# A change to a kernel

A Trainium2 kernel in raw Bass. Each change is traced through the code before it is run; then its result is given, and at the end why.

## The inputs

From the reference program:

~~~python
D_MODEL = 1024
BATCH = 1
SEQ = 1024
DEPTH = 1
DEC_BATCH = 8
DEC_SEQ = 8
PAST_LEN = 8192
PAGE_SIZE = 128
N_META = 16
H_R = 8
HD_R = 64
C_R = H_R * HD_R
D_W_LORA = 64
D_A_LORA = 64
D_G_LORA = 128
P_R = 3 * C_R + D_W_LORA + D_A_LORA + D_G_LORA
LNX_EPS = 64e-5
H_A = 8
H_KV = 4
HD_A = 64
C_A = H_A * HD_A
C_KV = H_KV * HD_A
H_IDX = 8
D_IDX = 64
TOPK_MAX = 256
P_A = C_A + 2 * C_KV + H_IDX * D_IDX + H_IDX + D_IDX
ROPE_THETA = 500000.0
ROT_FRAC = 4
Q_BLOCK = 128
P_G = 2 * D_MODEL
N_IN = P_R + P_A + P_G
D_FF = ((8 * D_MODEL // 3 + 127) // 128) * 128
CONV_W = 3
RMS_EPS = 1e-6
kernel_name = 'hybrid_rwkv7_dsa_step'
~~~

The reference program's inputs, by name, type and shape:

~~~text
x_prompt: float32 [1, 1024, 1024]
x_sample: float32 [8, 8, 1024]
cache_k: float32 [1, 640, 128, 4, 64]
cache_v: float32 [1, 640, 128, 4, 64]
cache_kidx: float32 [1, 640, 128, 64]
state_rwkv: float32 [1, 8, 8, 64, 64]
state_rwkv_shift: float32 [1, 8, 1792]
state_ffn_conv: float32 [1, 8, 2, 2816]
page_table: int32 [8, 64]
meta_tokens: float32 [16, 1024]
norm1_g: float32 [1, 1024]
w_in: float32 [1, 1024, 5448]
rwkv_mu: float32 [1, 1792]
rwkv_w0: float32 [1, 512]
rwkv_w_w2: float32 [1, 64, 512]
rwkv_a0: float32 [1, 512]
rwkv_w_a2: float32 [1, 64, 512]
rwkv_w_g2: float32 [1, 128, 512]
rwkv_k_k: float32 [1, 512]
rwkv_k_a: float32 [1, 512]
rwkv_r_k: float32 [1, 8, 64]
rwkv_lnx_g: float32 [1, 512]
rwkv_lnx_b: float32 [1, 512]
w_br_rwkv: float32 [1, 512, 1024]
w_br_attn: float32 [1, 512, 1024]
w_out: float32 [1, 1024, 1024]
norm2_g: float32 [1, 1024]
w_up: float32 [1, 1024, 5632]
conv_w: float32 [1, 3, 2816]
conv_b: float32 [1, 2816]
w_down: float32 [1, 2816, 1024]
final_norm_g: float32 [1024]
~~~

## The kernel

This version passes the check below. Parts that the changes do not touch are left out, as marked.

~~~python
import concourse.bass as bass
from concourse import mybir
from contextlib import ExitStack
F32 = mybir.dt.float32
I32 = mybir.dt.int32
U32 = mybir.dt.uint32
ALU = mybir.AluOpType
ACT = mybir.ActivationFunctionType
AX = mybir.AxisListType
D = 1024
KD = D // 128
N_META, SEQ = 16, 1024
TP = N_META + SEQ
# ... lines 14 to 27 left out
def project_attention(nc, I, xT, ident, T, k_out, v_out, ki_out, S):
# ... lines 29 to 31 left out
    with ExitStack() as sc:
# ... lines 33 to 36 left out
        ss = sc.enter_context(nc.sbuf_tensor("pa_ss", [128, NB], F32))
        rs = sc.enter_context(nc.sbuf_tensor("pa_rs", [128, NB], F32))
        mhalf = sc.enter_context(nc.sbuf_tensor("pa_mhalf", [128, 1], F32))
        ones = sc.enter_context(nc.sbuf_tensor("pa_ones", [128, 128], F32))
# ... lines 41 to 49 left out
        written, loaded, w_in, x_in = (
            [nc.alloc_semaphore(name=f"pa_{n}{i}") for i in range(k)]
            for n, k in (("written", 2), ("loaded", 3), ("w_in", 5), ("x_in", 3)))
        (g_in, ident_in, cs_in, gained, summed, rooted, gemm_done, copied, roped, turned, stored, spread,
         levelled) = (
            nc.alloc_semaphore(name=f"pa_{n}")
            for n in ("g_in", "ident_in", "cs_in", "gained", "summed", "rooted", "gemm_done", "copied", "roped",
                      "turned", "stored", "spread", "levelled"))
        with nc.Block() as block:
# ... lines 59 to 103 left out
            def _(pe):
                def turn(b):
# ... lines 106 to 119 left out
                    pe.transpose(PT[:, 10, 0:n], KID[0:n, b % 2, :], ident[0:n, 0:n]).then_inc(turned, 1)
                    if b >= 1:
                        pe.wait_ge(levelled, b)
                    pe.matmul(PR[:, 0:n], ones[0:n, :], diag[0:n, b % 2, 0:n], start=True,
                              stop=True).then_inc(spread, 1)
                for b, (r, n) in enumerate(BLOCKS):
                    for c in range(4):
                        if b >= 1:
                            pe.wait_ge(copied, 4 * (b - 1) + c + 1)
# ... lines 129 to 143 left out
            def _(act):
                def square(b):
                    r, n = BLOCKS[b]
                    act.wait_ge(loaded[b % 3], 16 * (b // 3 + 1))
                    act.activation(junk[0:n, :], X[0:n, b % 3, :], ACT.Square,
                                   accum_out=ss[0:n, b:b + 1]).then_inc(summed, 1)
                    act.drain()
                def store(b):
                    r, n = BLOCKS[b]
                    act.wait_ge(turned, b + 1)
# ... lines 154 to 158 left out
                for b, (r, n) in enumerate(BLOCKS):
                    act.wait_ge(rooted, b + 1)
                    if b >= 2:
                        act.wait_ge(turned, b - 1)
                        act.wait_ge(written[b % 2], 48 * (b // 2))
                    for c in range(4):
                        act.wait_ge(gemm_done, 4 * b + c + 1)
                        act.activation(H[0:n, b % 2, NC4 * c:NC4 * c + NC4], PG[0:n, c, 0:NC4],
                                       ACT.Copy, scale=rs[0:n, b:b + 1]).then_inc(copied, 1)
# ... lines 168 to 173 left out
            def _(dve):
# ... lines 175 to 179 left out
                def rope(b):
                    r, n = BLOCKS[b]
                    dve.wait_ge(copied, 4 * b + 4)
# ... lines 183 to 191 left out
                    dve.tensor_tensor(x2, t[0:n, 2], t[0:n, 3], ALU.add)
                    dve.drain()
                    if b >= 2:
                        dve.wait_ge(spread, b - 1)
# ... lines 196 to 202 left out
                def level(b):
                    r, n = BLOCKS[b]
                    dve.wait_ge(spread, b + 1)
# ... lines 206 to 228 left out
        in_offset=bass.IndirectOffsetOnAxis(ap=E["idx"][:, b:b + 1], axis=0)
    ).then_inc(kx_in[b % 2], 16)
CH = 64
COLS = [(0, 368), (368, 368), (736, 368)]
def prompt_and_project(nc, I, S, E, T, xT, KX, kx_in, ya_out, ya_dram, PM_dram, shift_out, gates, ident):
    QB = [(i, min(128, TP - 128 * i), min(128 * (i + 1), TP)) for i in (8, 7, 6, 5, 4, 3, 2, 1, 0)]
# ... lines 235 to 240 stand in the diff
        sc.enter_context(nc.cleanup_on_exit())
        def sb(name, shape, dt=F32):
            return sc.enter_context(nc.sbuf_tensor(f"dp_{name}", shape, dt))
        NR = 6
        RL = sb("RL", [128, NR, 512])
        SCORE = sb("SCORE", [128, sum(x for _, _, x in QB)])
        EQ, CUM, ones = (sb(n, [128, TP]) for n in ("EQ", "CUM", "ones"))
        bits, trial, step = (sb(n, [128, NS], I32) for n in ("bits", "trial", "step"))
        count, over, room = (sb(n, [128, NS]) for n in ("count", "over", "room"))
        P = sb("P", [128, 4, TP])
        PTS = sb("PTS", [128, 2, 9, 128])
        peak, npeak, den = (sb(n, [128, 4]) for n in ("peak", "npeak", "den"))
        YB = sb("YB", [128, 2, 4, 128])
# ... lines 254 to 259 stand in the diff
        mu, rest = sb("mu", [128, NT]), sb("rest", [128, NT])
        sh = sb("sh", [128, NT, NSEQ])
        SH = sb("SH", [128, NT, 1 + NSEQ])
        PS = sc.enter_context(nc.psum_tensor("dp_PS", [128, 8, 512], F32))
        PTB = [PS[:, x].rearrange("p (e n) -> p e n", e=4) for x in (4, 6)]
# ... lines 265 to 273 stand in the diff
        groups = lambda m: [(t, min(4, -(-m // 128) - t)) for t in range(0, -(-m // 128), 4)]
        NQ = len(QB)
        HEADS = [(0, None)] + [(j, h) for j in range(1, NQ) for h in range(8)]
        NH = len(HEADS)
        size = lambda u: (QB[HEADS[u][0]][2], 128 if u == 0 else QB[HEADS[u][0]][1])
        pieces = lambda j: [(c, w, h) for c, w in chunks(QB[j][2]) for h in (range(8) if j else (None,))]
        ORDER = [SEL[1], SEL[0]] + SEL[2:]
        dots0 = {j: sum(len(pieces(x)) for x in ORDER[:ORDER.index(j)]) for j in SEL}
        first_col = [sum(x for _, _, x in QB[:j]) for j in range(NQ)]
        all_pieces = [(j, p) for j in ORDER for p in range(len(pieces(j)))]
        tile0 = [sum(len(groups(size(v)[0])) for v in range(u)) for u in range(NH + 1)]
        teams = [[0]] + [[u, u + 1] for u in range(1, NH, 2)]
        NTEAM = len(teams)
        small = lambda x: size(teams[x][0])[0] <= 512
        EVERY = 20
# ... lines 289 to 295 stand in the diff
        def scores_of(u):
            m = size(u)[0]
            if u == 0:
                return PS[:, 0:3].rearrange("p b n -> p (b n)")
            if m <= 512:
                return PS[:, (u - 1) % 4]
            return PS[:, 2 * ((u - 1) % 2):2 * ((u - 1) % 2) + 2].rearrange("p b n -> p (b n)")
        with nc.Block() as block:
            @block.sync
            def _(sp):
                def load(p):
                    if p >= 2:
                        sp.wait_ge(product, 6 * (p - 1))
                    sp.dma_start(W[:, p % 2], I["w_rw"][:, p]).then_inc(w_in[p % 2], 16)
                def sends(u):
# ... lines 311 to 313 left out
                    if j == 2 and t >= NT:
                        sp.wait_ge(copied, u + 1)
                        sp.dma_start(gates[t - NT], PX[:, t % 2, 0:R]).then_inc(gate_out[t % 2], 16)
                    if j == 2 and t < NT:
                        sp.wait_ge(mixed, t + 1)
                        sp.dma_start(PM_dram[t], PMT[:, t % 2]).then_inc(pm_out[t % 2], 16)
                        if t == NT - 1:
                            sp.dma_start(shift_out, SH[:, :, :]).then_inc(sent, 16)
                def send_rows(j):
                    i, n, m = QB[j]
                    sp.wait_ge(placed, j + 1)
                    sp.dma_start(ya_dram[:, :, 128 * i:128 * i + n], YB[:, j % 2, :, 0:n]).then_inc(ya_out[j % 2], 16)
# ... lines 326 to 331 stand in the diff
                for dst, src in ((E["pt"], I["pt_half"]), (E["half"], I["half"]), (E["sel"], I["sel"])):
                    sp.dma_start(dst[...], src).then_inc(early_in, 16)
                for name, tile in (("qT", T["QT"]), ("kT", T["KT"])):
                    sp.dma_start(S[name], tile[:, :, TP:R]).then_inc(spilled[1], 16)
                wi = S["wi"].rearrange("(p s q) h -> s h q p", s=2, q=8)
                sp.wait_ge(spilled[0], 16)
                for s in range(2):
                    for h in range(8):
                        sp.dma_start(E["wcol"][64 * s + 8 * h:64 * s + 8 * h + 8, :], wi[s, h],
                                     allow_slow_non_contiguous=True).then_inc(early_in, 16)
                for v in range(AHEAD):
                    sends(v)
                for x, team in enumerate(teams):
# ... lines 345 to 355 left out
                sp.wait_ge(sent, 16)
                sp.wait_ge(indexed, 1)
            @block.tensor
            def _(pe):
                def unit(f, first=0, end=KD):
                    t, j = f // 3, f % 3
                    if first == 0 and f % 6 == 0:
                        pe.wait_ge(w_in[t // 2 % 2], 16 * (t // 4 + 1))
                    if first == 0 and f >= 2:
                        pe.wait_ge(copied, f - 1 if f < AHEAD else f)
                    c, w = COLS[j]
                    for k in range(first, end):
                        last = pe.matmul(bank(f)[:, 0:w], W[:, t // 2 % 2, k, 128 * (t % 2):128 * (t % 2) + 128],
                                         xT[:, k, c:c + w], start=k == 0, stop=k == KD - 1)
                    if end == KD:
                        last.then_inc(product, 1)
                def dot(j, p):
                    i, n, m = QB[j]
                    c, w, h = pieces(j)[p]
                    dots = dots0[j] + p
                    if dots >= 4:
                        pe.wait_ge(rectified, dots - 3)
                    if h is None:
                        pe.matmul(PS[:, dots % 4, 0:w], QIZ[:, :], T["KIT"][:, c:c + w],
                                  start=True, stop=True).then_inc(dotted, 1)
                        return
# ... lines 382 to 387 stand in the diff
                    pe.wait_ge(rectified, dots + 1)
                    pe.wait_ge(turned, 2)
                    if p == 2:
                        pe.wait_ge(weighted, dots0[0] + 1)
                    pe.matmul(PS[0:16, (5, 7)[p % 2], 0:w], WZ[:, :], RL[:, dots % NR, 0:w],
                              start=True, stop=True).then_inc(gathered, 1)
                def scores(x):
# ... lines 395 to 397 left out
                    if x == 0:
                        pe.wait_ge(padded, 1)
                        for c, w in chunks(m):
                            for kv in range(2):
                                last = pe.matmul(PS[:, c // 512, 0:w], QZ[:, kv, :], T["KT"][:, kv, c:c + w],
# ... lines 403 to 426 left out
                def values(team):
                    j, first = HEADS[team[0]]
                    m, n = size(team[0])
                    pe.wait_ge(untiled, tile0[team[-1] + 1])
                    if first == 0:
                        pe.wait_ge(placed, j)
                    for t in range(-(-m // 128)):
                        w = min(128, m - 128 * t)
                        for u in team:
                            h = HEADS[u][1]
                            a, o, v = HD * (h % 2), 128 * (h // 2), 128 * (h // 4) + HD * (h % 2)
                            last = pe.matmul(PO[a:a + HD, o:o + n], T["V"][0:w, t, v:v + HD], PTS[0:w, u % 2, t, 0:n],
                                             start=t == 0, stop=128 * t + w == m, skip_group_check=True)
                    last.then_inc(summed, len(team))
                def packed_values():
                    pe.wait_ge(untiled, tile0[1])
                    for g in range(2):
                        for t in range(-(-TP // 128)):
                            w = min(128, TP - 128 * t)
                            heads = PTS[0:w, 0, t, :].rearrange("p (x y q) -> p x y q", y=2, q=16)
                            for y in range(2):
                                a, v = HD * y, 128 * g + HD * y
                                out = PO[a:a + HD].rearrange("p (e q) -> p e q", e=4)[:, 2 * g:2 * g + 2, 0:16]
                                last = pe.matmul(out, T["V"][0:w, t, v:v + HD], heads[:, 2 * g:2 * g + 2, y, :],
                                                 start=t == 0, stop=128 * t + w == TP, skip_group_check=True)
                    last.then_inc(summed, 1)
                for d, (j, p) in enumerate(all_pieces):
                    if d == 4:
                        pe.wait_ge(padded, 1)
                        pe.transpose(PS[:, 5, 0:16], WD[:, :], ident[0:16, 0:16]).then_inc(turned, 1)
                    dot(j, p)
                    if 0 <= d - dots0[0] - 3 < 3:
                        gather(d - dots0[0] - 3)
                    if d % EVERY == EVERY - 1:
# ... lines 461 to 468 stand in the diff
                    if asked == x + 1 < NTEAM:
                        scores(asked)
                        asked += 1
                    f = fill_of[x]
                    tile_up(team[0])
                    if fills(x):
                        unit(f, 0, KD // 2)
                    if len(team) > 1:
                        tile_up(team[1])
                    if fills(x):
                        unit(f, KD // 2, KD)
# ... lines 480 to 484 left out
                    else:
                        values(team)
            @block.scalar
            def _(act):
                def evacuate(u):
# ... lines 490 to 492 left out
                    seqs = px[:, 1 + TP:].rearrange("p (b q) -> p b q", q=9)
                    if j == 0:
                        if t >= 2:
                            act.wait_ge(mixed, min(t - 1, NT))
# ... lines 497 to 502 left out
                    act.wait_ge(product, u + 1)
                    if t >= NT:
                        act.activation(px[:, c:c + w], ps[:, 0:w], ACT.Copy)
                    else:
                        act.activation(pm[:, c:c + w], ps[:, 0:w], ACT.Copy, scale=rest[:, t:t + 1])
                        if c + w <= TP:
                            act.activation(px[:, 1 + c:1 + c + w], ps[:, 0:w], ACT.Copy, scale=mu[:, t:t + 1])
                        else:
                            last_rows = ps[:, TP - c:w].rearrange("p (b q) -> p b q", q=8)
                            act.activation(px[:, 1 + c:1 + TP], ps[:, 0:TP - c], ACT.Copy, scale=mu[:, t:t + 1])
                            act.activation(seqs[:, :, 1:9], last_rows, ACT.Copy, scale=mu[:, t:t + 1])
                            act.activation(SH[:, t, 0:1], ps[:, TP - c - 1:TP - c], ACT.Copy)
                            act.activation(SH[:, t, 1:], last_rows[:, :, 7], ACT.Copy)
                    act.drain().then_inc(copied, 1)
                def rectify(j, p):
                    i, n, m = QB[j]
                    c, w, h = pieces(j)[p]
                    dots = dots0[j] + p
                    act.wait_ge(dotted, dots + 1)
                    if dots >= NR:
                        act.wait_ge(weighted, dots - NR + 1)
                    if h is None:
                        n = 128
                    act.activation(RL[0:n, dots % NR, 0:w], PS[0:n, dots % 4, 0:w], ACT.Relu).then_inc(rectified, 1)
                def exponential(u):
                    m, n = size(u)
                    act.wait_ge(peaked, u + 1)
                    act.activation(P[0:n, u % 4, 0:m], P[0:n, u % 4, 0:m], ACT.Exp,
                                   bias=npeak[0:n, u % 4:u % 4 + 1], scale=HD ** -0.5,
                                   accum_out=den[0:n, u % 4:u % 4 + 1])
                    act.drain().then_inc(expd, 1)
                def untile(u):
# ... lines 535 to 537 left out
                    for b, (t, k) in enumerate(groups(m)):
# ... lines 539 to 554 left out
                act.wait_ge(zeroed, 1)
# ... lines 556 to 558 left out
                for d, (j, p) in enumerate(all_pieces):
# ... lines 560 to 562 left out
                for f in range(AMONG, AHEAD):
                    evacuate(f)
                exponential(0)
                for x, team in enumerate(teams):
# ... lines 567 to 573 left out
                    if not small(x):
                        for u in teams[x + 1]:
                            exponential(u)
                    if HEADS[team[-1]][1] in (None, 7):
                        place(HEADS[team[0]][0])
            @block.gpsimd
            def _(pool):
                for i in range(2):
# ... lines 582 to 587 stand in the diff
                    pool.wait_ge(copied, 3 * t + 3)
                    pool.tensor_tensor(pm[:, 0:TP], pm[:, 0:TP], px[:, 0:TP], ALU.add)
                    pool.tensor_tensor(later_rows, later_rows, seqs[:, :, 0:8], ALU.add)
                    pool.drain().then_inc(mixed, 1)
                pool.wait_ge(masked, 1)
                for h in range(8):
                    pool.dma_start(P[16 * h:16 * h + 16, 3, :], SCORE[0:16, 0:TP]).then_inc(spread, 16)
                pool.wait_ge(indexed, 1)
                gather_keys(pool, I, E, KX, kx_in, 0)
                pool.wait_ge(product, NU)
                gather_keys(pool, I, E, KX, kx_in, 1)
            @block.vector
            def _(dve):
                def causal(tile, j, low):
                    i, n, m = QB[j]
                    w = m - 128 * i
                    dve.scalar_tensor_tensor(tile[0:n, 128 * i:m], later[0:n, 0:w], low, tile[0:n, 128 * i:m],
                                             ALU.mult, ALU.add)
                    dve.drain()
                def weigh(j, p):
                    i, n, m = QB[j]
                    c, w, h = pieces(j)[p]
                    dots = dots0[j] + p
                    score = SCORE[0:n, first_col[j] + c:first_col[j] + c + w]
                    if h is None:
                        dve.wait_ge(gathered, p + 1)
                        dve.tensor_copy(score, PS[0:16, (5, 7)[p % 2], 0:w])
# ... lines 615 to 620 left out
                        dve.tensor_scalar(score, rl, wi, None, ALU.mult)
                    else:
                        dve.scalar_tensor_tensor(score, rl, wi, score, ALU.mult, ALU.add)
                    dve.drain().then_inc(weighted, 1)
                    if p == len(pieces(j)) - 1:
                        causal(SCORE[:, first_col[j]:first_col[j] + m], j, LOW)
# ... lines 627 to 649 stand in the diff
                        dve.drain()
# ... lines 651 to 657 stand in the diff
                    i, n, m = QB[j]
                    mask = scored_of(j)
                    if m > TOPK:
                        x = SEL.index(j)
                        least = bits[0:n, x:x + 1].bitcast(F32)
                        eq, cum = EQ[0:n, 0:m], CUM[0:n, 0:m]
                        dve.tensor_scalar(eq, mask, least, None, ALU.is_equal)
                        dve.drain()
                        dve.tensor_tensor_scan(cum, ones[0:n, 0:m], eq, 0.0, ALU.mult, ALU.add)
# ... lines 667 to 669 left out
                        dve.scalar_tensor_tensor(mask, mask, least, cum, ALU.is_gt, ALU.add)
                        dve.drain()
                        dve.tensor_scalar(mask, mask, BIG, -BIG, ALU.mult, ALU.add)
# ... lines 673 to 675 left out
                    causal(SCORE[:, first_col[j]:first_col[j] + m], j, -BIG)
                def pad():
                    dve.memset(QZ[:, :, :], 0.0)
                    dve.drain()
                    for y in range(2):
                        for g in range(2):
                            half, e = slice(HD * y, HD * y + HD), slice(2 * g, 2 * g + 2)
                            dve.tensor_copy(QZ[half, g, :].rearrange("p (x y q) -> p x y q", y=2, q=16)[:, e, y, :],
                                            T["QT"][half, e, 1024:TP])
# ... lines 685 to 687 left out
                    for y in range(2):
                        half = slice(HD * y, HD * y + HD)
                        dve.tensor_copy(index[half, :, y, :], T["QIT"][half, :, 1024:TP])
# ... lines 691 to 694 left out
                    dve.drain().then_inc(padded, 1)
                def peak_of(u):
# ... lines 697 to 699 left out
                    if u == 0:
                        dve.wait_ge(spread, 16 * 8)
                    mask = P[:, 3, 0:m] if u == 0 else scored_of(HEADS[u][0])
                    dve.tensor_tensor_reduce(out=P[0:n, s, 0:m], in0=scores_of(u)[0:n, 0:m], in1=mask,
                                             scale=1.0, scalar=-3.4e38, op0=ALU.add, op1=ALU.max,
                                             accum_out=peak[0:n, s:s + 1])
# ... lines 706 to 719 left out
                for d, (j, p) in enumerate(all_pieces):
                    weigh(j, p)
                    if d == 4:
                        dve.wait_ge(turned, 1)
                        dve.tensor_copy(WZ[:, :], PS[:, 5, 0:16])
                        dve.drain().then_inc(turned, 1)
                dve.wait_ge(early_in, 19 * 16)
                dve.tensor_scalar(E["idx"][:, :], E["pt"][:, :], 2.0, E["half"][:, 0:1], ALU.mult, ALU.add)
# ... lines 728 to 733 left out
                dve.drain().then_inc(indexed, 1)
                bisect()
                for j in range(NQ):
                    choose(j)
                    if j == 0:
                        dve.drain().then_inc(masked, 1)
# ... lines 740 to 750 left out
def sample_scores(nc, I, E, low, KX, SCT, kx_in, ya_out, sent, PM_dram, SC, ident):
    NR = 4 * 4
    with ExitStack() as sc:
        sc.enter_context(nc.cleanup_on_exit())
        def sb(name, shape, dt=F32):
            return sc.enter_context(nc.sbuf_tensor(f"ss_{name}", shape, dt))
# ... lines 757 to 764 left out
        PS = sc.enter_context(nc.psum_tensor("ss_PS", [128, 4, 512], F32))
# ... lines 766 to 768 left out
        (woven, turned, evacuated, dotted, rectified, weighted, placed, ready,
         own_dotted, own_rectified, own_weighted, own_placed, own_sent,
         low_in) = (nc.alloc_semaphore(name=f"ss_{n}") for n in names)
        with nc.Block() as block:
            @block.sync
            def _(sp):
# ... lines 775 to 784 left out
                for p in range(4):
                    sp.wait_ge(placed, 4 * p + 4)
                    for t in range(4):
                        rows = SCT[32 * t:32 * t + 16, p % 2].rearrange("p r n -> p (r n)")
                        early, late = SC[16 * p:16 * p + 16, :], SC[64 + 16 * p:64 + 16 * p + 16, :]
                        if t < 2:
                            sp.dma_start(early[:, 2048 * t:2048 * t + 2048], rows).then_inc(sent[p % 2], 16)
                        elif t == 2:
                            sp.dma_start(early[:, 4096:HALF], rows[:, 0:HALF - 4096]).then_inc(sent[p % 2], 16)
                            sp.dma_start(late[:, 0:6144 - HALF], rows[:, HALF - 4096:]).then_inc(sent[p % 2], 16)
                        else:
                            sp.dma_start(late[:, 6144 - HALF:PAST - HALF], rows).then_inc(sent[p % 2], 16)
# ... lines 797 to 803 left out
            def _(act):
                def weave(p):
                    for s in range(2):
                        act.wait_ge(kx_in[s], 16 * (p + 1))
                        if p >= 2:
                            act.wait_ge(turned, 16 * (p - 1))
# ... lines 810 to 816 left out
                for c in range(4 * NR):
                    act.wait_ge(dotted, c // 2 + 1)
                    if c >= 8:
                        act.wait_ge(weighted, c // 4 - 1)
                    act.activation(RL[:, c % 8, :], PS[:, c % 4, :], ACT.Relu).then_inc(rectified, 1)
# ... lines 822 to 827 left out
            def _(pe):
# ... lines 829 to 841 left out
                def turn(g):
# ... lines 843 to 850 left out
                    last.then_inc(turned, 1)
# ... lines 852 to 865 left out
                def weights(r):
# ... lines 867 to 874 left out
                    last.then_inc(weighted, 1)
# ... lines 876 to 887 left out
            def _(dve):
                def keep_turned(g):
# ... lines 890 to 892 left out
                    dve.wait_ge(turned, g + 1)
                    dve.tensor_copy(KT[:, p % 2, 4 * (g % 16):4 * (g % 16) + 4, :], PK[:, g % 2]).then_inc(evacuated, 1)
                def place(r):
                    dve.wait_ge(weighted, r + 1)
                    if r % 4 == 0 and r >= 8:
                        dve.wait_ge(sent[r // 4 % 2], 80)
# ... lines 899 to 917 left out
def rwkv_factors(nc, I, PM_dram, PM, low, F, PL, pats, pats_in, sc_sent):
# ... lines 919 to 924 left out
    with ExitStack() as sc:
        sc.enter_context(nc.cleanup_on_exit())
        def sb(name, shape, dt=F32):
            return sc.enter_context(nc.sbuf_tensor(f"rf_{name}", shape, dt))
# ... lines 929 to 936 left out
        W0, W1, A0, A1, G0, G1, PC = (
            sc.enter_context(nc.psum_tensor(f"rf_P{i}", [128, 512], F32)) for i in range(7))
# ... lines 939 to 943 left out
        (small_in, keep_in, hsum_in, k_in, r_in, v_in, squared, sq_done, bounded, rooted, inverted, w_done, a_done,
         g_done, back_done, bonus_done, w_read, a_read, g_read, summed, mapped, normed, bonused, exps,
         bonus_read) = (nc.alloc_semaphore(name=f"rf_{n}") for n in names)
# ... lines 947 to 1107 left out
def rwkv_chunks(nc, I, PM, F, PL, pats, pats_in, M, soon, s_out, ss_out, yr_dram, ya_dram, SC_dram, gates, ident):
    with ExitStack() as sc:
        sc.enter_context(nc.cleanup_on_exit())
        def sb(name, shape, dt=F32):
            return sc.enter_context(nc.sbuf_tensor(f"rc_{name}", shape, dt))
# ... lines 1113 to 1135 left out
        (started, padded, gram, g_dve, g_act, w1_done, w1_read, wt_read, u_done, u_read, y_done, y_read,
         s_done, s_read, spread, ss_done, ss_read, ss_new, ss_in, mean_done, centred, squared, var_done, var_read,
         deviated, rooted, back_done, gated, yr_ready) = (nc.alloc_semaphore(name=f"rc_{n}") for n in names)
        yr_out = nc.alloc_semaphore(name="rc_yr_out")
        z_ready, q_done, q_read, z_done = (
            [nc.alloc_semaphore(name=f"rc_{n}{i}") for i in range(2)]
# ... lines 1142 to 1155 left out
        before = lambda c: sum(levels(x) for x in range(c % 2, c, 2))
# ... lines 1157 to 1169 left out
        with nc.Block() as block:
            @block.sync
            def _(sp):
                sp.dma_start(SS[:, :, :, :], I["state"]).then_inc(ss_in, 16)
                sp.wait_ge(ss_new, 4)
                sp.dma_start(ss_out, SS[:, :, :, :]).then_inc(soon["sent"], 16)
                for b in range(LASTB):
                    c, w = YC[b]
                    if b == 3:
                        sp.wait_ge(gram, 4 * SHORT)
                        sp.wait_ge(padded, 1)
# ... lines 1181 to 1197 left out
                sp.dma_start(s_out, ST[:, :, :]).then_inc(soon["sent"], 16)
                c, w = YC[LASTB]
                sp.wait_ge(yr_ready, LASTB + 1)
                sp.dma_start(yr_dram[:, :, c:c + w], F["G"][:, :, c:c + w]).then_inc(soon["sent"], 16)
            @block.gpsimd
            def _(pool):
# ... lines 1204 to 1210 left out
                pool.drain().then_inc(padded, 1)
            @block.tensor
            def _(pe):
# ... lines 1214 to 1233 left out
                def gram_b(n):
                    if n == SHORT:
                        pe.wait_ge(padded, 1)
# ... lines 1237 to 1340 left out
                def sample_state(p):
                    pe.wait_ge(g_act, SAMPLE + 1)
                    pe.wait_ge(y_read, p + 1)
                    pe.wait_ge(spread, p + 1)
# ... lines 1345 to 1476 left out
            def _(dve):
# ... lines 1478 to 1501 left out
                def level_z(n, l):
# ... lines 1503 to 1505 left out
                    dve.tensor_tensor(z, z, square_of(s), ALU.add).then_inc(z_ready[s], 1)
# ... lines 1507 to 1513 left out
                def spread_sample(p):
# ... lines 1515 to 1519 left out
                    dve.drain().then_inc(spread, 1)
# ... lines 1521 to 1643 left out
def tail(nc, I, S, M, soon, gates, yr_dram, ya_dram, v_out, conv_out, y, ident):
# ... lines 1645 to 1647 left out
    with ExitStack() as sc:
        sc.enter_context(nc.cleanup_on_exit())
        def sb(name, shape, dt=F32):
            return sc.enter_context(nc.sbuf_tensor(f"tl_{name}", shape, dt))
        KV, SC, VAL, IDX, YT, G, WM, XR = (M[n] for n in ("KV", "SC", "VAL", "IDX", "YT", "G", "WM", "XR"))
# ... lines 1653 to 1680 left out
        VN = sb("VN", [TS, 256])
# ... lines 1682 to 1687 left out
        R0, R1, R2, PSUM_S, K0, K1, PSS, PY = (
            sc.enter_context(nc.psum_tensor(f"tl_P{i}", [128, 512], F32)) for i in range(8))
# ... lines 1690 to 1697 left out
        (small_in, list_in, late_in, zeroed, branched, merged, projected, x1_done, squared,
# ... lines 1699 to 1701 left out
         g_ready) = (
             nc.alloc_semaphore(name=f"tl_{n}") for n in names)
        freed = [nc.alloc_semaphore(name=f"tl_freed{i}") for i in range(3)]
        wu_in, wd_in, kv_in, y_out = (
            [nc.alloc_semaphore(name=f"tl_{n}{i}") for i in range(k)]
            for n, k in (("wu_in", 2), ("wd_in", 3), ("kv_in", 4), ("y_out", 2)))
        wm_in, g_in, xr_in, yr_in, ya_in, sc_in, sent = (
# ... lines 1709 to 1723 left out
        with nc.Block() as block:
            @block.sync
            def _(sp):
# ... lines 1727 to 1764 left out
                for g in range(3):
# ... lines 1766 to 1775 left out
                    else:
                        sp.wait_ge(sent, 16 * 5)
# ... lines 1778 to 1810 left out
            def _(pe):
# ... lines 1812 to 1822 left out
                def sums(n, first):
# ... lines 1824 to 1827 left out
                    pe.wait_ge(totalled, (LAST - 1) * (n - BY_PE + 1))
# ... lines 1829 to 1862 left out
                def rows(g):
                    pe.wait_ge(xn_done, 16 * g + 16)
                    for i in range(6):
# ... lines 1866 to 1870 left out
                        last.then_inc(turned, 1)
# ... lines 1872 to 1898 left out
                def slot(s):
# ... lines 1900 to 1935 left out
                    if s >= 4 and s % 2 == 0:
# ... lines 1937 to 1940 left out
                        for t in range(3):
                            for q in range(4):
                                r, n = 32 * q, 4 * h + q
                                w = 128 if t < 2 else TS
                                values = KV[:, n % 16, t, 256:512] if t < 2 else VN[:, :]
# ... lines 1946 to 2003 left out
            def _(act):
                def square(i):
# ... lines 2006 to 2010 left out
                    if n >= BY_PE and t >= 3:
                        act.wait_ge(totalled, (LAST - 1) * (n - BY_PE) + t - 2)
# ... lines 2013 to 2021 left out
                def rows(g):
                    for i in range(6):
                        r, n = row_blocks[i // 2]
                        act.wait_ge(turned, 6 * g + i + 1)
# ... lines 2026 to 2102 left out
                for g in range(3):
                    for u in range(16):
                        open_gate(16 * g + u)
                    if g == 0:
                        act.wait_ge(zeroed, 1)
# ... lines 2108 to 2134 left out
            def _(pool):
                pool.wait_ge(sent, 16 * 5)
                pool.memset(AL[:, :], 0.0)
                pool.memset(eps[:, :], EPS)
                pool.drain().then_inc(zeroed, 1)
# ... lines 2140 to 2144 left out
                for f in range(BY_POOL):
# ... lines 2146 to 2152 left out
                    if f == LISTED + 1:
                        pool.wait_ge(keyed, 1)
                        pool.dma_start(K2[0:64, :], key[:, 0:128]).then_inc(spread, 16)
                        pool.dma_start(K2[64:128, :], key[:, 128:256]).then_inc(spread, 16)
# ... lines 2157 to 2168 left out
            def _(dve):
# ... lines 2170 to 2182 left out
                def steps(a, b):
# ... lines 2184 to 2213 left out
                def total(n, t):
                    if n >= BY_PE and 1 <= t < LAST:
                        dve.wait_ge(squared, KD * n + t + 1)
                        dve.tensor_tensor(TOTAL[:, :], TOTAL[:, :], SQ[:, t % 2, :], ALU.add)
                        dve.drain().then_inc(totalled, 1)
                def scale(n):
# ... lines 2220 to 2222 left out
                    if n and n % 2 == 0:
                        dve.wait_ge(turned, 3 * n)
# ... lines 2225 to 2227 left out
                def lists():
# ... lines 2229 to 2242 left out
                    dve.wait_ge(spread, 32)
# ... lines 2244 to 2322 left out
                for g in range(3):
# ... lines 2324 to 2327 left out
                    for u in range(16):
                        branch(g, u)
                        if g == 0 and u == 1:
                            dve.wait_ge(sc_in, 16)
                            dve.wait_ge(late_in, 16)
                            dve.wait_ge(sent, 16 * 5)
# ... lines 2334 to 2387 left out
def program(nc, I, O, stop=99):
    ctx = ExitStack()
    with ctx:
        def sb(name, shape, dt=F32):
            return ctx.enter_context(nc.sbuf_tensor(name, shape, dt))
# ... lines 2393 to 2411 left out
        F = {n: early[:, 4 * R * i:4 * R * i + 4 * R].rearrange("p (c r) -> p c r", c=4)
             for i, n in enumerate(("B", "G", "RKK"))}
        signals = lambda n, k: [nc.alloc_semaphore(name=f"{n}{i}") for i in range(k)]
        kx_in, ya_out, sc_sent = signals("kx_in", 2), signals("ya_out", 2), signals("sc_sent", 2)
        soon = {"wm_in": signals("wm_in", 2), "g_in": signals("g_in", 4), "xr_in": signals("xr_in", 2)}
        soon.update({n: nc.alloc_semaphore(name=n) for n in ("yr_in", "ya_in", "sc_in", "sent")})
        with ExitStack() as hold:
            def sh(name, shape):
                return hold.enter_context(nc.sbuf_tensor(name, shape, F32))
# ... lines 2421 to 2430 left out
        with ExitStack() as hold:
            def sr(name, shape):
                return hold.enter_context(nc.sbuf_tensor(name, shape, F32))
# ... lines 2434 to 2436 left out
            pats_in = nc.alloc_semaphore(name="pats_in")
# ... lines 2438 to 2441 left out
def shape_constants():
# ... lines 2443 to 2446 left out
    pos = np.concatenate([np.arange(TP), np.tile(PAST + np.arange(QS), NSEQ)]).astype(f)
    angle = pos[:, None] * inv.astype(f)[None, :]
# ... lines 2449 to 2465 left out
    keep[0:TP:CH] = 0
    keep[TP:R:QS] = 0
    return {
        "cos": by_block(np.cos(angle)), "sin": by_block(np.sin(angle)), "ident": np.eye(128, dtype=f),
        "half": (p % 2).astype(f)[:, None], "sel": sel.astype(f),
        "late": np.where(np.arange(QS)[None, :] > (p % QS)[:, None], f(LOW), f(0)),
        "ones_all": np.ones((128, 128), f),
        "own": (np.arange(TS)[:, None] // QS == np.arange(NSEQ)).astype(f),
        "masks": np.stack(masks, 1).astype(f),
        "seqm": (row[:, None] // QS == np.arange(NSEQ)).astype(f),
        "ones_pair": (p[:, None] // 64 == p[None, :] // 64).astype(f),
        "hsum32": np.concatenate([of_pair, np.zeros((128, 4, 24))], 2).astype(f),
        "hback32": np.tile(np.concatenate([of_pair, np.zeros((128, 4, 24))], 2).transpose(2, 1, 0), (3, 1, 1)).astype(f),
# ... lines 2479 to 2484 stand in the diff
    col = lambda v, n: v.reshape(n, 128).T
    pt = a["page_table"]
    tiled = lambda w: w.reshape(-1, 128, w.shape[1]).transpose(1, 0, 2)
    dsa = a["w_in"][0][:, P_R:P_R + P_A]
    q = dsa[:, 0:512].reshape(D, 2, 2, 2, HD).transpose(0, 1, 3, 2, 4).reshape(D, 512)
    dsa = np.concatenate([q, dsa[:, 512:768], dsa[:, 1024:1536], dsa[:, 1544:1608], dsa[:, 768:1024],
# ... lines 2491 to 2519 left out
def kernel(**inputs):
# ... lines 2521 to 2533 left out
    y, k, v, ki, shift, sp, ss, conv = (np.asarray(got[f"out_{n}"]) for n in _OUTS)
    shift = shift.transpose(2, 1, 0).reshape(1 + NSEQ, P_R)
    sp = sp.reshape(2, 64, 4, 64).transpose(2, 0, 3, 1).reshape(1, 1, 8, 64, 64)
# ... lines 2537 to 2539 left out
    return (c(y[N_META:TP]).reshape(1, SEQ, D), c(y[TP:]).reshape(NSEQ, QS, D),
            c(k[:TP]).reshape(1, 1, TP, 4, 64), c(v[:TP]).reshape(1, 1, TP, 4, 64),
            c(ki[:TP]).reshape(1, 1, TP, 64), c(sp), c(shift[:1]).reshape(1, 1, P_R),
            c(conv[:1]).reshape(1, 1, 2, DFF),
            c(k[TP:]).reshape(1, NSEQ, QS, 4, 64), c(v[TP:]).reshape(1, NSEQ, QS, 4, 64),
            c(ki[TP:]).reshape(1, NSEQ, QS, 64), c(ss), c(shift[1:]).reshape(1, NSEQ, P_R),
            c(conv[1:]).reshape(1, NSEQ, 2, DFF))
~~~

## The check

Each version is built for the chip and then run in the instruction-level simulator with its race detector on. The run must end, and the outputs must be finite and agree with the reference within bounds. A version can fail by a data race, a semaphore race, a deadlock, NaN or inf, wrong values, a read of memory that it has not written, or a refusal by the build. The simulator fills memory that was never written with NaN and refuses most reads of bytes that still belong to an earlier tile.

## Change 1, to the kernel above

~~~diff
--- before.py
+++ after.py
@@ -235,6 +235,8 @@
     chunks = lambda m: [(c, min(512, m - c)) for c in range(0, m, 512)]
     SEL = [j for j, (_, _, m) in enumerate(QB) if m > TOPK]
     NS = len(SEL)
+    PW16 = TP // 8
+    ROUNDS, SPACING = 33, 12
     NT = P_R // 128
     NU = 3 * (NT + 2 * D // 128)
     with ExitStack() as sc:
@@ -254,6 +256,7 @@
         QZ = sb("QZ", [128, 2, 128])
         QIZ, WD, WZ = sb("QIZ", [128, 128]), sb("WD", [16, 128]), sb("WZ", [128, 16])
         later = sb("later", [128, 128])
+        PACK, part, same = sb("PACK", [128, PW16]), sb("part", [128, 1]), sb("same", [128, 128])
         W = sb("W", [128, 2, KD, 256])
         PX = sb("PX", [128, 2, 1 + TP + NSEQ * 9])
         PMT = sb("PMT", [128, 2, R])
@@ -265,9 +268,11 @@
         PO = PS[:, 5]
         names = ("small_in", "later_in", "dotted", "rectified", "weighted", "scored", "peaked", "expd", "normed", "tiled",
                  "untiled", "summed", "placed", "zeroed", "padded", "turned",
-                 "gathered", "masked", "spread", "early_in", "indexed", "product", "copied", "mixed", "sent")
+                 "gathered", "masked", "spread", "early_in", "indexed", "product", "copied", "mixed", "sent", "packed", "same_in",
+                 "tallied", "totalled")
         (small_in, later_in, dotted, rectified, weighted, scored, peaked, expd, normed, tiled, untiled, summed, placed,
-         zeroed, padded, turned, gathered, masked, spread, early_in, indexed, product, copied, mixed, sent) = (nc.alloc_semaphore(name=f"dp_{n}") for n in names)
+         zeroed, padded, turned, gathered, masked, spread, early_in, indexed, product, copied, mixed, sent, packed,
+         same_in, tallied, totalled) = (nc.alloc_semaphore(name=f"dp_{n}") for n in names)
         w_in, gate_out, pm_out, spilled = (
             [nc.alloc_semaphore(name=f"dp_{n}{i}") for i in range(2)]
             for n in ("w_in", "gate_out", "pm_out", "spilled"))
@@ -289,7 +294,7 @@
         AMONG = len(all_pieces) // EVERY
         def fills(x):
             m = size(teams[x][0])[0]
-            return int(m >= 512 or m == 384 and x % 2 == 0)
+            return int(m >= 384 or m == 256 and x % 2 == 0)
         AHEAD = NU - sum(fills(x) for x in range(NTEAM))
         fill_of = [AHEAD + sum(fills(y) for y in range(x)) for x in range(NTEAM)]
         bank = lambda f: PS[:, (4, 6)[f % 2]] if f < AHEAD else PS[:, 7]
@@ -326,6 +331,7 @@
                 load(0)
                 sp.dma_start(S["wi"], T["WI"][TP % 128:TP % 128 + TS, NB - 1, :]).then_inc(spilled[0], 16)
                 sp.dma_start(later[:, :], I["later"]).then_inc(later_in, 16)
+                sp.dma_start(same[:, :], I["same16"]).then_inc(same_in, 16)
                 sp.dma_start(mu[:, :], I["mu"]).then_inc(small_in, 16)
                 sp.dma_start(sh[:, :, :], I["shift"]).then_inc(small_in, 16)
                 load(1)
@@ -382,6 +388,9 @@
                     a = HD * (h % 2)
                     pe.matmul(PS[0:n, dots % 4, 0:w], T["QIT"][a:a + HD, h // 2, 128 * i:128 * i + n],
                               T["KIT"][a:a + HD, c:c + w], start=True, stop=True).then_inc(dotted, 1)
+                def total(r):
+                    pe.wait_ge(tallied, r + 1)
+                    pe.matmul(PS[:, 5, 0:1], same[:, :], part[:, :], start=True, stop=True).then_inc(totalled, 1)
                 def gather(p):
                     c, w, _ = pieces(0)[p]
                     dots = dots0[0] + p
@@ -461,8 +470,14 @@
                         unit(d // EVERY)
                 pe.wait_ge(rectified, len(all_pieces))
                 scores(0)
-                for f in range(AMONG, AHEAD):
-                    unit(f)
+                pe.wait_ge(same_in, 16)
+                steps = [(f, k) for f in range(AMONG, AHEAD) for k in range(KD)]
+                for i, (f, k) in enumerate(steps):
+                    unit(f, k, k + 1)
+                    if i % SPACING == SPACING - 1 and i // SPACING < ROUNDS:
+                        total(i // SPACING)
+                for r in range(len(steps) // SPACING, ROUNDS):
+                    total(r)
                 pe.wait_ge(copied, AHEAD)
                 asked = 1
                 for x, team in enumerate(teams):
@@ -582,6 +597,11 @@
                     pool.memset(PX[:, i, 0:1], 0.0)
                 pool.drain().then_inc(zeroed, 1)
                 for t in range(NT):
+                    if t == 2:
+                        pool.wait_ge(weighted, dots0[0] + len(pieces(0)) + 1)
+                        for x in range(8):
+                            pool.dma_start(PACK[16 * x:16 * x + 16, :], SCORE[0:16, PW16 * x:PW16 * x + PW16]
+                                           ).then_inc(packed, 16)
                     px, pm = PX[:, t % 2], PMT[:, t % 2]
                     seqs = px[:, 1 + TP:].rearrange("p (b q) -> p b q", q=9)
                     later_rows = pm[:, TP:R].rearrange("p (b q) -> p b q", q=8)
@@ -627,23 +647,30 @@
                 def scored_of(j):
                     i, n, m = QB[j]
                     return SCORE[0:n, first_col[j]:first_col[j] + m]
-                def tally(values, op, result):
+                def tally(r, values, op, result):
+                    dve.tensor_scalar(EQ[:, 0:PW16], PACK[:, :], values(128, 0), None, op, ALU.add, accum_out=part[:, :])
+                    dve.drain().then_inc(tallied, 1)
                     for x, j in enumerate(SEL):
                         i, n, m = QB[j]
-                        dve.tensor_scalar(EQ[0:n, 0:m], scored_of(j), values(n, x), None, op, ALU.add,
-                                          accum_out=result[0:n, x:x + 1])
-                        dve.drain()
+                        if x:
+                            dve.tensor_scalar(EQ[0:n, 0:m], scored_of(j), values(n, x), None, op, ALU.add,
+                                              accum_out=result[0:n, x:x + 1])
+                            dve.drain()
+                    dve.wait_ge(totalled, r + 1)
+                    dve.tensor_copy(result[:, 0:1], PS[:, 5, 0:1])
+                    dve.drain()
                 def bisect():
                     dve.memset(count[:, :], 0.0)
                     dve.memset(over[:, :], 0.0)
                     dve.drain()
-                    tally(lambda n, x: 0.0, ALU.is_ge, count)
+                    dve.wait_ge(packed, 16 * 8)
+                    tally(0, lambda n, x: 0.0, ALU.is_ge, count)
                     dve.tensor_scalar(bits[:, :], count[:, :], float(TOPK), -1.0, ALU.is_ge, ALU.add)
                     dve.drain()
                     dve.tensor_scalar(trial[:, :], bits[:, :], 1 << 30, None, ALU.bitwise_xor)
                     dve.drain()
                     for b in range(30, -1, -1):
-                        tally(lambda n, x: trial[0:n, x:x + 1].bitcast(F32), ALU.is_ge, count)
+                        tally(31 - b, lambda n, x: trial[0:n, x:x + 1].bitcast(F32), ALU.is_ge, count)
                         dve.tensor_scalar(step[:, :], count[:, :], float(TOPK), float(1 << b), ALU.is_ge, ALU.mult)
                         dve.drain()
                         dve.tensor_tensor(bits[:, :], bits[:, :], step[:, :], ALU.bitwise_xor)
@@ -651,7 +678,7 @@
                         if b:
                             dve.tensor_scalar(trial[:, :], bits[:, :], 1 << (b - 1), None, ALU.bitwise_xor)
                             dve.drain()
-                    tally(lambda n, x: bits[0:n, x:x + 1].bitcast(F32), ALU.is_gt, over)
+                    tally(32, lambda n, x: bits[0:n, x:x + 1].bitcast(F32), ALU.is_gt, over)
                     dve.tensor_scalar(room[:, :], over[:, :], -1.0, float(TOPK), ALU.mult, ALU.add)
                     dve.drain()
                 def choose(j):
@@ -2479,6 +2506,7 @@
         "hsum": of_pair.astype(f), "hback": of_pair.transpose(2, 1, 0).astype(f),
         "keep": np.tile(keep, (128, 1)),
         "later": (p[None, :] > p[:, None]).astype(f),
+        "same16": (p[None, :] % 16 == p[:, None] % 16).astype(f),
     }
 def laid_out(a):
     import numpy as np
~~~

### Trace

1. The diff, hunk by hunk.
- Constants: `PW16 = TP // 8` = 130, `ROUNDS, SPACING = 33, 12`.
- SBUF: `PACK` [128,130], `part` [128,1], `same` [128,128].
- Semaphores: `packed`, `same_in`, `tallied`, `totalled`.
- `fills`: more teams carry a projection unit, so `AHEAD`, `fill_of` and `bank` shift.
- Sync: one load of `same` from `I["same16"]`.
- PE: `total(r)`, a matmul into bank 5 column 0. The loop over units becomes steps of one k each, with totals in between.
- GpSimd: at `t == 2`, eight DMAs from `SCORE[0:16]` into `PACK`.
- DVE: `tally` takes a round `r`, counts block 0 on `PACK`, and takes the sum from bank 5. `bisect` waits on `packed`.
- Host: the constant `same16`.

2. Sizes. TP is 1040, so QB[0] is (8, 16, 1040), QB[1] has m = 1024, then 896, 768, 640, 512, 384, 256, 128. The line that sets `TOPK` is left out; with `TOPK_MAX = 256` it gives SEL = j 0 to 6. `ORDER` is 1, 0, 2, 3, 4, 5, 6. Pieces: 16 for j=1, 3 for j=0, then 16, 16, 16, 8, 8, in all 83. So `dots0[0]` = 16 and `AMONG` = 83 // 20 = 4. A TOPK that admitted m = 256 and 128 as well would give 99 pieces, still 4, so the number does not hang on the unseen line there.

3. `fills` and `AHEAD`. NT = 1792 / 128 = 14 and NU = 3 * 30 = 90. There are 33 teams: team 0, then four for each j of 1 to 8. The new rule fills team 0, the 24 teams of j = 1 to 6, and teams 26 and 28 of j = 7: 27 in all. `AHEAD` = 63. Units 4 to 62 run before the teams, 59 of them; fills 63 to 89 run among the teams in bank 7. The counts cover all 90 units once.

4. Does splitting a unit into steps break its accumulation? `unit(f, k, k + 1)` has `start=k == 0` and `stop=k == KD - 1`, waits only where `first == 0`, and increments `product` only where `end == KD`. Totals write bank 5, units write banks 4 and 6. The Trainium skill's PSUM page says that a matmul's `first_mm` clears the bits of its own 2 KiB bank only, so a total between two k steps leaves the open group alone.

5. Where do the totals fall? `steps` has 59 * 8 = 472 entries. Total r is issued after step i = 12r + 11: r = 0 after i = 11, r = 1 after 23, r = 16 after 203, r = 32 after 395. 472 // 12 = 39, so `range(39, 33)` is empty and all 33 are issued once. Step 11 is f = 4 + 11 // 8 = 5, k = 3. So `total(0)` stands in the middle of unit 5; its last k steps, i = 12 to 15, come behind it on the PE queue.

6. What does `total(0)` wait for? `pe.wait_ge(tallied, r + 1)` is `tallied` >= 1. The only increment is `dve.drain().then_inc(tallied, 1)` in `tally`. The first call is `tally(0, ...)` in `bisect`, behind `dve.wait_ge(packed, 16 * 8)`. So the PE stops until the eight `PACK` DMAs have landed.

7. When does GpSimd issue them? They stand under `if t == 2:` in `for t in range(NT)`, so rounds t = 0 and t = 1 must be over first. Round 0 has `pool.wait_ge(copied, 3 * t + 3)` = 3, round 1 has 6. The pool's sequencer cannot pass the second wait before `copied` reaches 6.

8. Who brings `copied` to 6? The printed increment is `act.drain().then_inc(copied, 1)`, once at the end of each `evacuate(u)`, after `act.wait_ge(product, u + 1)`. ACT's `for f in range(AMONG, AHEAD): evacuate(f)` takes f = 4, then f = 5, which needs `product` >= 6. `product` moves by one at the end of a unit (`if end == KD`). Units 0 to 3 ran at d = 19, 39, 59, 79 and unit 4 ended at step 7, which makes 5. The sixth comes from unit 5 at step 15.

9. Could some other path supply the sixth? `unit` has the sole `product` increment in the printed PE code, and the PE's own wait `pe.wait_ge(copied, f - 1 ...)` shows that `copied` counts units. A few lines of the PE and ACT blocks are left out, but fills take later unit numbers and stand behind these steps in program order. The cycle is: PE at `tallied` >= 1 needs DVE; DVE at `packed` >= 128 needs GpSimd; GpSimd at `copied` >= 6 needs ACT; ACT at `product` >= 6 needs PE steps 12 to 15, behind the wait. A wait blocks later instructions of its own queue, so no schedule gets out.

10. Is there an off-by-one that would spare it? With AMONG = 3, step 11 would lie in unit 4, earlier still. Only AMONG = 5 would have unit 5 finished at step 7, and that needs 100 pieces, more than the 99 that all blocks give. The cycle stands.

11. The `PACK` source. `pool.wait_ge(weighted, dots0[0] + len(pieces(0)) + 1)` = 20. Piece 18 is the last of block 0, and `causal` with its drain follows it on DVE, then piece 19's drain increments to 20. So the rows read are final. Columns 130x to 130x + 130 for x = 0 to 7 end at 1040.

12. The bank 5 exchange. DVE waits `totalled` >= r + 1 before it copies `PS[:, 5, 0:1]` and drains, and the PE's next total waits for `tallied` r + 2, which DVE issues after that drain. `part` is rewritten only after `totalled`. Earlier users of bank 5 (the transpose and gathers 0 and 2) are read by DVE before `bisect`. No collision appears.

13. The arithmetic. Partition 16x + q of `PACK` holds row q's slice x; `same16` is 1 where partitions agree modulo 16, so the matmul sums eight slices into all 128 partitions, and column 0 of `bits` and `trial` stays right for every copy. `same` is loaded behind `pe.wait_ge(same_in, 16)`. The new SBUF is 520 + 4 + 512 bytes a partition; the total is not printed.

14. Weighing. The data flow, ordering and layout of the new round look sound, but the placing does not: `total(0)` sits before the end of unit 5, and GpSimd packs only after unit 5 has been evacuated. That four-engine cycle is met on every schedule and precedes any output. The forecast is a hang.

Verdict before the run: it deadlocks (chance of passing: 3 in 100).

### Result

The version deadlocked.

~~~text
DeadlockException: Deadlock detected!
simulate(): machine quiescent with 33 timeline(s) still parked — deadlock:
  core 0 I-1036: parked on SemWait { wait: SyncWait { sync_type: semaphore, id: 139, ant_name: Some("dp_product"), wait_mode: sem_ge_imm, wait_value: Some(6), wait_reg: None }, receive_overhead_ns: 0 }
  core 0 I-1382: parked on SemWait { wait: SyncWait { sync_type: semaphore, id: 145, ant_name: Some("dp_tallied"), wait_mode: sem_ge_imm, wait_value: Some(1), wait_reg: None }, receive_overhead_ns: 29 }
  core 0 I-3449: parked on SemWait { wait: SyncWait { sync_type: semaphore, id: 139, ant_name: Some("dp_product"), wait_mode: sem_ge_imm, wait_value: Some(6), wait_reg: None }, receive_overhead_ns: 8 }
[cut]
~~~

## Trying a fix

Steps 6 to 9 found this cycle: one line is parked on `dp_tallied` >= 1, which is `total(0)`, and another on `dp_product` >= 6, which is `evacuate(5)`. The repair must issue the `PACK` copies before GpSimd needs `copied` >= 6; round 1 offers that.

~~~diff
--- before.py
+++ after.py
@@ -598,5 +598,5 @@
                 pool.drain().then_inc(zeroed, 1)
                 for t in range(NT):
-                    if t == 2:
+                    if t == 1:
                         pool.wait_ge(weighted, dots0[0] + len(pieces(0)) + 1)
                         for x in range(8):
~~~

At the head of round 1 GpSimd has needed only `copied` >= 3, which units 0 to 2 supply among the dots, before any total. The wait for `weighted` >= 20 still guards the `SCORE` rows, and DVE reaches it without GpSimd's loop over t. No count, buffer or semaphore changes. What remains is a fault behind the deadlock, in the newly shifted fills or in a left-out line that pairs with them. Chance of passing: 87 in 100.

The patched version passed the check.

The pass confirms that the cycle is gone and that no second fault lay behind it in the simulator; the patched version was not run on a chip. The patch cures the fault: totals stay among the k steps, and the copies still wait for `weighted` >= 20. "The repair must issue" is too strong: placing `total(0)` behind step 15 would also break the cycle. Two lines park on `dp_product` >= 6: `evacuate(5)` waits for that count, and so does `load(2)` on the sync queue, by `sp.wait_ge(product, 6 * (p - 1))`; the lines do not name their engines. That `copied` reaches 3 among the dots rests on left-out ACT lines, but the printed wait in `unit` asks for `copied` >= 4 at unit 5, so it is past 3 before `total(0)`.

## Why change 1 failed

A wait at the head of a queue holds back all later work of that queue, so no increment that its count needs may depend on that work, even through other engines. Before the change the PE had no `total` among its units, and `bisect` waited for no GpSimd copy, so unit 5 did not wait for `bisect`.

A chip would hang too (not run): the waits are unsatisfiable in program order, and the Trainium skill's page on hangs lists an unsatisfiable set of semaphore waits as a cause.

The trace in hindsight. The forecast was right, and by the true cause. Steps 5 to 9 decided it and hold, as do 83 pieces, `AHEAD` 63, 472 steps and step 11 on recounting. Step 2 rests on the left-out `TOPK` line, though it shows that 99 pieces still give 4, and step 10 shows that an `AMONG` of 3 would hang as well; step 9 rests partly on left-out PE and ACT lines, and the parked `product` and `tallied` waits settle it. In step 14 "precedes any output" is unsupported: `project_attention` takes `k_out`, and its call order is left out. The patched version keeps the bank 5 exchange of step 12 and the sum of step 13, so its pass supports them in the simulator.

To carry over. When a wait is placed inside a queue's stream of work, follow its producer back through every engine, including waits of earlier loop rounds ahead of the producer, and check that none needs work queued behind the new wait.
